# A change to a kernel

A Trainium2 kernel in raw Bass. Each change is traced through the code before it is run; then its result is given, and at the end why.

## The inputs

From the reference program:

~~~python
D_MODEL = 1024
BATCH = 1
SEQ = 1024
DEPTH = 2
N_META = 16
HEAD_DIM = 128
HA = 4
HB = 4
DA = HA * HEAD_DIM
DB = HB * HEAD_DIM
CONV_WIDTH = 4
CHUNK = 64
Q_BLOCK = 128
W_IN_COLS = 4 * DA + 2 * HA + 3 * DB
SSM_WIDTH = D_MODEL
GROUP = 16
N_GROUPS = SSM_WIDTH // GROUP
STATE = 64
D_FF = int(math.ceil(8 * D_MODEL / 3 / 256)) * 256
N_EVEN = (DEPTH + 1) // 2
N_ODD = DEPTH // 2
EPS = 1e-6
kernel_name = "hybrid_deltanet_stickbreak_s5_trunk"
~~~

The reference program's inputs, by name, type and shape:

~~~text
x: float32 [1, 1024, 1024]
meta_tokens: float32 [16, 1024]
norm_mix_pre: float32 [2, 1024]
norm_mix_post: float32 [2, 1024]
norm_ffn_pre: float32 [2, 1024]
norm_ffn_post: float32 [2, 1024]
ffn_w_gate: float32 [2, 1024, 2816]
ffn_w_up: float32 [2, 1024, 2816]
ffn_w_down: float32 [2, 2816, 1024]
hyb_w_in: float32 [1, 1024, 3592]
hyb_conv_w: float32 [1, 4, 1536]
dn_a_log: float32 [1, 4]
dn_dt_bias: float32 [1, 4]
dn_out_norm: float32 [1, 128]
hyb_w_out: float32 [1, 1024, 1024]
ssm_w_in: float32 [1, 1024, 1024]
ssm_lambda_re: float32 [1, 64, 64]
ssm_lambda_im: float32 [1, 64, 64]
ssm_log_step: float32 [1, 64]
ssm_b_re: float32 [1, 64, 64, 16]
ssm_b_im: float32 [1, 64, 64, 16]
ssm_c_re: float32 [1, 64, 16, 64]
ssm_c_im: float32 [1, 64, 16, 64]
ssm_d: float32 [1, 1024]
ssm_w_glu: float32 [1, 1024, 2048]
~~~

## The kernel

This version passes the check below. Parts that the changes do not touch are left out, as marked.

~~~python
from contextlib import ExitStack
import numpy as np
import concourse.bass as bass
from concourse import mybir
F32 = mybir.dt.float32
F32R = mybir.dt.float32r
I32 = mybir.dt.int32
ALU = mybir.AluOpType
ACT = mybir.ActivationFunctionType
P = 128
N_META, SEQ, D = 16, 1024, 1024
T = N_META + SEQ
KT = D // P
HEADS = 4
# ... lines 15 to 21 left out
BLOCKS = (T + P - 1) // P
# ... lines 23 to 41 left out
STREAM = [
# ... lines 43 to 45 left out
    ("w_out_b", 1, [2, 3, 4, 5, 0, 1]),
# ... lines 47 to 60 left out
HB = P // 2
# ... lines 62 to 76 left out
GROUPS_BEFORE = {"gates": 0, "in_proj": 3, "w_out_a": 87, "w_out_b": 93, "ssm_in": 111, "glu_a": 135, "glu_b": 147}
# ... lines 78 to 84 left out
def turn_group(g):
    hd, i = divmod(g, BLOCKS)
    return 3 + hd * (3 + sum(HEAD_GROUPS)) + sum(HEAD_GROUPS[0:i]) + (3 if i > V_AT and hd < HEADS - 1 else 0)
# ... lines 88 to 127 left out
def dn_views(carve):
    v = {"rows": carve(0, T_ROWS), "cols": carve(T_ROWS, BLOCKS, HEADS), "state": carve(1188, 512)}
    for s in range(2):
# ... lines 131 to 135 left out
        pair = lambda i, half: carve(at + 512 * i + 256 * half, HEADS, HB)
        v[s]["x"], v[s]["xt"] = pair(9, 0), pair(9, 1)
        v[s]["m"] = [pair(11, half) for half in range(2)]
        v[s]["p"] = pair(12, 0)
        v[s]["kd"], v[s]["kd_off"] = pair(14, 0), pair(14, 1)
# ... lines 141 to 253 left out
def trunk(nc, xT, wstream, small_in, const_in, s5_in, outT):
    with ExitStack() as ctx:
# ... lines 256 to 294 left out
        psum = ctx.enter_context(nc.psum_tensor("psum", [P, 8, 512], F32))
        bank = [psum[:, i, :] for i in range(8)]
# ... lines 297 to 302 left out
        def over_heads(m):
            return m.rearrange("p (a c) -> p a c", a=1).to_broadcast([P, HEADS, HB])
        half_rows = [slice(0, HB), slice(HB, P)]
        def blocks2(b):
            return b[:, 0:HEADS * HB].rearrange("p (h c) -> p h c", h=HEADS)
        def h4(v):
            return v.rearrange("p (h c) -> p h c", h=HEADS)
# ... lines 310 to 316 left out
        group_done = sem("group_done")
        group_free = sem("group_free")
# ... lines 319 to 325 left out
        nm_high = sem("nm_high")
# ... lines 327 to 333 left out
        glu_mul = sem("glu_mul")
# ... lines 335 to 343 left out
        sk = {k: sem("sb_" + k) for k in (
            "loaded0", "loaded1", "stay_masked", "beta_masked", "z", "stay", "beta", "w", "w_t", "wt_sb", "o", "o_hi", "o_lo")}
# ... lines 346 to 384 left out
        def acc_complete(r, c, half):
            if r == 1:
                return group_free, 6 + GROUPS_BEFORE["w_out_b"] + 6 * (c + 1)
            if r == 3:
                return glu_mul, 3 + 15 + 3 * (c + 1)
# ... lines 390 to 399 left out
        def last_reader(name, i, slot):
# ... lines 401 to 405 left out
            if name == "ssm_in":
                return group_done, GROUPS_BEFORE[name] + (3 * slot + 15 if i else 8 + slot + 1)
            if name == "w_out_b" or (name == "glu_b" and i == 1):
                return group_done, GROUPS_BEFORE[name] + i * 18 + 12 + slot + 1
            at = GROUPS_BEFORE[name] + i * 12
# ... lines 411 to 415 left out
        def _(sp):
# ... lines 417 to 423 left out
            def load_out_weights(m, s):
                sp.dma_start(z["b"][s], s5_set[m][:, N_SET_A:N_SET_ALL]).then_inc(s5[f"b_loaded{s}"], 16)
            def load_u(m):
                if m >= U_BUFS:
                    sp.wait_ge(s5["y"], m - U_BUFS + 1)
                if m < 4:
                    sp.wait_ge(u_stored[m], 16 * 2)
                else:
                    sp.wait_ge(u_moved[m % 2], 16 * (m // 2 - 1))
                sp.dma_start(s5_u_in[m % U_BUFS].rearrange("p g j -> p (g j)"),
                             s5_u[m].rearrange("t (c g) j -> (t c) (g j)", g=GPT)).then_inc(s5[f"u_loaded{m % U_BUFS}"], 16)
            def load_y(m):
                sp.wait_ge(s5["y_stored"], 16 * (m + 2))
                sp.wait_ge(s5["gelu"], m + 1)
                sp.dma_start(z["yh"].rearrange("p (r j) -> p r j", r=CH),
                             s5_y[m].rearrange("(r c) (g j) -> (c g) r j", r=CH, g=GPT)
                             ).then_inc(s5["y_loaded"], 16)
            def copy_toeplitz(m):
                sp.wait_ge(s5["k_stored"], (m + 2) * (16 * CH))
                for t in range(CH):
                    sp.dma_start(s5_set[m][t * G_CH:t * G_CH + G_CH, A_TOEPLITZ:N_SET_ALL].rearrange("c (g w) -> c g w", g=GPT),
                                 s5_k[:, m, :, t * G_CH:t * G_CH + P]).then_inc(s5["t_stored"], 16)
            def s5_first_loads(m):
                load_phases(m)
                load_out_weights(m, m)
                load_u(m)
            def s5_tile(m):
                s = m % 2
                if m + 4 < KT:
                    sp.wait_ge(s5["v"], m + 1)
                    load_win(m + 4)
                if m + 2 < KT:
                    sp.wait_ge(s5["x"], m + 1)
                    load_phases(m + 2)
                if m:
# ... lines 459 to 467 stand in the diff
                a, n = CUTS[c]
                sp.dma_start(first_h[c][:, :, 0:n], xT[:, :, a:a + n]).then_inc(first_loaded[c], 16)
            for at, end in ((C_INCL, C_LEVEL), (C_SEL, N_CONST_USED)):
                sp.dma_start(const[:, at:end], const_in[:, at:end]).then_inc(zeros_written, 16)
            masks = lambda x: x.rearrange("p (l c) -> p l c", c=P)
            for half, r in enumerate(half_rows):
                cols = slice(HB * half, HB * half + HB)
                at, end = C_LEVEL, C_LEVEL + P * (LEVELS - 1)
                sp.dma_start(masks(const[r, at:end])[:, :, 0:HB], masks(const_in[r, at:end])[:, :, cols]
                             ).then_inc(zeros_written, 16)
                sp.dma_start(const[r, end:end + HB], const_in[r, C_ID:C_ID + P][:, cols]).then_inc(zeros_written, 16)
            def by_channel(name, slab):
                return slab.rearrange("(g c) w -> c g w", g=GPT) if name[0:3] == "glu" else slab
            for name, count, slots in STREAM:
                base = first_slab(name)
                def load(i, name=name, slots=slots, base=base, js=range(SLOTS)):
                    for j, slot in list(enumerate(slots))[js.start:js.stop]:
                        n = base + i * len(slots) + j
                        sp.wait_ge(split_done, n + 1)
                        sp.dma_start(stage[:, slot % 2, :], by_channel(name, wstream[n])
                                     ).then_inc(stage_loaded[slot % 2], 16)
                if name == "ssm_in":
                    load(0)
                    sp.wait_ge(s5["set_stored"], 16 * KT + 16)
                    sp.wait_ge(x_ready, 14)
                    load_win(0)
                    load_win(1)
                    load(1, js=range(0, 2))
                    sp.sem_inc(s5["gelu"], 1)
                    sp.wait_ge(x_ready, 18)
                    sp.wait_ge(s5["t_stored"], 16 * CH * KT)
# ... lines 499 to 528 left out
        def _(pool):
# ... lines 530 to 540 left out
                        pool.wait_ge(*last_reader(before, i - 1, slot))
                    elif slot in last_of:
                        pool.wait_ge(*last_reader(*last_of[slot], slot))
                    if name == "glu_a" and j == 3:
                        pool.wait_ge(s5["x"], KT)
                    if name == "in_proj" and before is None and j in (1, 2):
                        pool.wait_ge(x_ready, 4 if j == 1 else 6)
                    per_block = lambda w: w.rearrange("p (k c) -> p k c", c=P)
                    if name == "ssm_in":
                        per_block = lambda w: w.rearrange("p (k c g) -> p k c g", c=G_CH, g=GPT)
                        src = stage[:, h, :].rearrange("p (k g c) -> p k c g", c=G_CH, g=GPT)
                        ones_block = ones.rearrange("p (a c g) -> p a c g", a=1, c=G_CH).to_broadcast([P, KT, G_CH, GPT])
                    else:
                        src, ones_block = per_block(stage[:, h, :]), all_ones
                    pool.tensor_tensor(per_block(w_hi[:, slot, :]), src, ones_block, ALU.mult).then_inc(high_split, 1)
                    pool.wait_ge(high_split, n + 1)
                    pool.tensor_tensor(per_block(w_lo[:, slot, :]), src, per_block(w_hi[:, slot, :]).bitcast(F32),
                                       ALU.subtract).then_inc(split_done, 1)
            all_ones = ones.rearrange("p (a c) -> p a c", a=1).to_broadcast([P, KT, P])
            pool.wait_ge(params_loaded, 32)
            def mask_diagonals():
                sv = sb_views(carve)
                for g in range(HEADS * BLOCKS):
                    q0, nq, nk = query_block(g % BLOCKS)
                    stay, beta = sv["stay"][g % 2][0:nq, q0:nk], sv["beta"][g % 3][0:nq, q0:nk]
                    pool.wait_ge(sk["stay"], g + 1)
                    pool.affine_select(stay, stay, [[-1, nq]], ALU.is_gt, 1.0, base=0, channel_multiplier=1
                                       ).then_inc(sk["stay_masked"], 1)
                    pool.wait_ge(sk["beta"], g + 1)
                    pool.affine_select(beta, beta, [[-1, nq]], ALU.is_gt, 0.0, base=0, channel_multiplier=1
                                       ).then_inc(sk["beta_masked"], 1)
# ... lines 572 to 577 stand in the diff
                elif count > 2:
                    with pool.Fori(1, count) as i:
                        split(name, slots, i, name)
                for slot in slots:
                    last_of[slot] = (name, count - 1)
        @block.tensor
        def _(pe):
            mm = pe.matmul
            def gemm(out, slot, k, xk, cut, first, last, hi=x_hi, lo=x_lo):
                a, n = cut
                wk = slice(k * P, k * P + P)
                mm(out[:, 0:n], w_hi[:, slot, wk], hi[:, xk, a:a + n], start=first, stop=False)
                mm(out[:, 0:n], w_hi[:, slot, wk], lo[:, xk, a:a + n], start=False, stop=False)
                return mm(out[:, 0:n], w_lo[:, slot, wk], hi[:, xk, a:a + n], start=False, stop=last)
            def tile_groups(name, i, group0, js=None):
                _, slots = slots_of(name)
                for j, slot in list(enumerate(slots))[js or slice(None)]:
                    pe.wait_ge(split_done, split_value(name, i, j))
                    for c, cut in enumerate(CUTS):
                        g = group0 + (i * len(slots) + j) * len(CUTS) + c
                        pe.wait_ge(group_free, g + 1)
                        for k in range(KT):
                            last = gemm(bank[(j * len(CUTS) + c) % 6], slot, k, k, cut, k == 0, k == KT - 1)
                        last.then_inc(group_done, 1)
            def halved_gemm(out, slot, cut, piece):
                a, n = cut
                for k in range(KT):
                    if k % 4 == 0:
                        pe.wait_ge(nm_high, 2 * piece + k // 4 + 1)
                    wk = slice(k * P, k * P + P)
                    mm(out[:, 0:n], w_hi[:, slot, wk], x_hi[:, k, a:a + n], start=k == 0, stop=False)
# ... lines 609 to 618 left out
            def cut_groups(name, i, group0, c, places):
                _, slots = slots_of(name)
                for p in places:
                    j = out_tile(c, p)
                    pe.wait_ge(split_done, split_value(name, i, j))
                    pe.wait_ge(group_free, group0 + len(slots) * c + p + 1)
# ... lines 625 to 627 left out
            def glu_groups(name, i, item, pair, c, parts=(0, 1)):
                _, slots = slots_of(name)
                for v in parts:
                    pe.wait_ge(split_done, split_value(name, i, 2 * pair + v))
                    if v == 0:
                        pe.wait_ge(glu_mul, item + 1)
                    for k in range(KT):
                        last = gemm(glu_bank(item, v), slots[2 * pair + v], k, k, LATE_CUTS[c], k == 0, k == KT - 1)
                    last.then_inc(group_done, 1)
            def norm_sum(r, c, m):
                n = cuts_of(r)[c][1]
                e = norm_event(r, c, m)
                sums, sq = sums_of(r, c), first_sq[c] if r == 0 else sq_halves
                if r == 0:
                    if c == 2:
                        pe.wait_ge(nm_normed, 2)
                elif r == 4 and c == 2:
                    pe.wait_ge(act_f32, 12 * PAIRS + 1)
                elif r == 4 and c:
                    pe.wait_ge(nm_resid, 2 * (3 * (r - 1) + c))
                elif r and not m:
                    pe.wait_ge(nm_normed, 2 * (3 * r + c))
                elif r:
                    pe.wait_ge(nm_resid, 2 * (3 * (r - 1) + c + 1))
                planes = KT // 2 if folded(r) else KT
                if folded(r):
                    pe.wait_ge(nm_folded, fold_event(r, c, m) + 1)
                for k in range(planes):
                    if k % 4 == 0 and not folded(r):
                        pe.wait_ge(nm_square, 2 * e + k // 4 + 1)
                    last = mm(sums[:, 0:n], ones, sq[k // 4][:, k % 4, 0:n], start=(k == 0), stop=(k == planes - 1))
                last.then_inc(nm_sum, 1)
# ... lines 660 to 672 left out
                    last = mm(o, zb["m"][1][:, q, :], zb["cc"][1][:, q, :, :], start=False, stop=True)
                last.then_inc(s5["k"], 1)
            def ffn(layer, r):
                name = f"ffn{layer}"
                base = layer * PAIRS
                def hidden(i, c, f, piece=None, between=None):
                    pe.wait_ge(split_done, split_value(name, i, 2 * f + 1))
                    step = (base + i) * 6 + 2 * c + f
                    pe.wait_ge(act_f32, step + 1)
                    for s in (2 * f, 2 * f + 1):
                        if s % 2 and between is not None:
                            norm_sum(*between)
                        if s == 0 and piece is not None:
                            last = halved_gemm(bank[s], s, cuts_of(r)[c], piece)
                            continue
                        for k in range(KT):
                            last = gemm(bank[s], s, k, k, cuts_of(r)[c], k == 0, k == KT - 1)
                    last.then_inc(gu_done, 1)
                def down(i, c):
                    pe.wait_ge(act_ready, (base + i) * 6 + 2 * c + 2)
                    for m in range(KT):
                        if m % 4 == 0:
                            pe.wait_ge(split_done, split_value(name, i, 4 + m // 4))
                        pe.wait_ge(down_free, (base + i) * 24 + c * 8 + m + 1)
                        b = bank[4 + (8 * c + m) % DOWN_BANKS]
                        slot = 4 + m // 4
                        for kk in range(2):
                            last = gemm(b, slot, kk * 4 + m % 4, kk, cuts_of(r)[c], kk == 0, kk == 1, act_hi, act_lo)
                        last.then_inc(down_done, 1)
                def pair(i):
                    for c in range(3):
# ... lines 704 to 714 stand in the diff
                down(0, 1)
                down(0, 2)
                with pe.Fori(1, end - 1) as i:
                    for c in range(3):
                        hidden(i, c, 0)
                        if layer == 0 and c == 1:
                            build_turn(i - 1, 0)
                        hidden(i, c, 1)
                        if layer == 0 and c == 1:
                            build_turn(i - 1, 1)
                    if layer == 0:
                        build_k(i - 1)
                    for c in range(3):
                        down(i, c)
                pair(end - 1)
                down(end - 1, 0)
                down(end - 1, 1)
                hidden(end, 0, 0)
                hidden(end, 0, 1)
                down(end - 1, 2)
                hidden(end, 1, 0)
                down(end, 0)
                hidden(end, 1, 1)
                norm_sum(r + 1, 0, 0)
                hidden(end, 2, 0)
                down(end, 1)
                if r + 1 < 4:
                    norm_sum(r + 1, 0, 1)
                hidden(end, 2, 1)
                norm_sum(r + 1, 1, 0)
                down(end, 2)
                if r + 1 == 4:
                    norm_sum(4, 2, 0)
            pe.wait_ge(params_loaded, 32)
            for c in range(3):
                norm_sum(0, c, 1)
            pe.wait_ge(group_free, 6)
# ... lines 752 to 766 left out
            def in_proj_steps(first, count):
                for at in range(first, first + count):
# ... lines 769 to 772 left out
                    if k == 0:
                        if c == 0:
                            pe.wait_ge(split_done, split_value("in_proj", i, j))
                        pe.wait_ge(group_free, g + 1 if tile == 0 else 6 + g)
# ... lines 777 to 782 left out
            b_p, b_up, b_t, b_s0, b_s1, b_x, b_y, b_z = (
                bank[0], up_bank[:, 0:HEADS * HB], up_bank[:, HEADS * HB:2 * HEADS * HB], *bank[3:8])
            def heads(f):
                for h in range(HEADS):
# ... lines 787 to 827 left out
            def dn_level_p(n, lev):
# ... lines 829 to 836 left out
                if lev == LEVELS - 1:
                    pe.wait_ge(dn["kd"], n + 1)
                    low, high = half_rows
                    for h in range(HEADS):
                        last = mm(o[high, h, :], w["kd_off"][low, h, :], w["x"][low, h, :], start=True, stop=True)
                else:
                    pe.wait_ge(dn["masked"], masked_event(n, lev) + 1)
                    for h in range(HEADS):
# ... lines 845 to 847 left out
            def dn_level_up(n, lev):
# ... lines 849 to 858 left out
                if lev == LEVELS - 1:
                    low, high = half_rows
                    for h in range(HEADS):
                        last = mm(o[low, h, :], w["p"][high, h, :], h4(w["u"])[high, h, HB:P], start=True, stop=True)
                if lev < end and lev < LEVELS - 2:
                    for h in range(HEADS):
                        for r in half_rows:
                            last = mm(o[r, h, :], w["xt"][r, h, :], w["p"][r, h, :], start=True, stop=True)
                if lev == LEVELS - 2:
                    low = half_rows[0]
                    for h in range(HEADS):
                        mm(o[low, h, :], w["xt"][low, h, :], w["p"][low, h, :], start=True, stop=True)
                if lev == min(end, LEVELS - 2):
                    for h in range(HEADS):
# ... lines 873 to 959 left out
            def sb_values(hd):
                pe.wait_ge(sk[f"loaded{hd % 2}"], 48 * (hd // 2 + 1))
                for n, j0 in enumerate(range(0, BLOCKS, 4)):
                    g = value_group(hd) + n
                    if g > 1:
                        pe.wait_ge(sk["wt_sb"], g - 1)
# ... lines 966 to 969 left out
                    last.then_inc(sk["w_t"], 1)
            def sb_scores(g):
                hd, i = divmod(g, BLOCKS)
                q0, nq, nk = query_block(i)
                if i == 0:
                    pe.wait_ge(sk[f"loaded{hd % 2}"], 48 * (hd // 2 + 1))
                if g > 1:
                    pe.wait_ge(sk["beta"], g if i in (0, BLOCKS - 1) else g - 1)
# ... lines 978 to 982 left out
                last.then_inc(sk["z"], 1)
            def sb_turn(g):
                _, nq, nk = query_block(g % BLOCKS)
                pe.wait_ge(sk["w"], g + 1)
                for n, j0 in enumerate(range(0, g % BLOCKS + 1, 4)):
                    t = turn_group(g) + n
                    pe.wait_ge(sk["wt_sb"], t - 1)
                    for j in range(j0, min(j0 + 4, g % BLOCKS + 1)):
                        w = min(P, nk - j * P)
                        last = pe.transpose(bank[4 + t % 2][0:w, j % 4 * P:j % 4 * P + nq],
                                            sv["beta"][g % 3][0:nq, j * P:j * P + w], ident[0:nq, 0:nq])
                    last.then_inc(sk["w_t"], 1)
            def sb_out(g):
                hd, i = divmod(g, BLOCKS)
                _, nq, nk = query_block(i)
                pe.wait_ge(sk["wt_sb"], turn_group(g) + HEAD_GROUPS[i])
                if g > 1:
                    pe.wait_ge(sk["o_lo"], g - 1)
                for j in range(i + 1):
                    w = min(P, nk - j * P)
                    last = mm(bank[6 + g % 2][:, 0:nq], sv["vt"][hd % 2][0:w, j * P:j * P + P],
                              sv["wt"][g % 2][0:w, j, 0:nq], start=(j == 0), stop=(j == i))
                last.then_inc(sk["o"], 1)
            pe.wait_ge(group_free, 6 + GATE_GROUPS + len(CUTS) * N_PROJ)
            sb_values(0)
            sb_scores(0)
            sb_scores(1)
            for g in range(HEADS * BLOCKS):
                sb_turn(g)
                if g + 2 < HEADS * BLOCKS:
                    sb_scores(g + 2)
                sb_out(g)
                if g % BLOCKS == V_AT and g // BLOCKS < HEADS - 1:
                    sb_values(g // BLOCKS + 1)
            pe.wait_ge(dn["out"], 2)
            pe.wait_ge(sk["o_lo"], HEADS * BLOCKS)
            tile_groups("w_out_a", 0, GROUPS_BEFORE["w_out_a"])
            g0 = GROUPS_BEFORE["w_out_b"]
            cut_groups("w_out_b", 0, g0, 0, range(6))
            for c in (1, 2):
# ... lines 1023 to 1029 stand in the diff
                    pe.wait_ge(split_done, split_value("ssm_in", i, j))
                    g = GROUPS_BEFORE["ssm_in"] + 12 * i + 4 * c + j
                    pe.wait_ge(group_free, g + 1)
                    if (i, j) == (0, 0):
                        halved_gemm(bank[4 * c % 6], 0, CUTS[c], 6 + c).then_inc(group_done, 1)
                        continue
                    for k in range(KT):
                        last = gemm(bank[(4 * c + j) % 6], j, k, k, CUTS[c], k == 0, k == KT - 1)
                    last.then_inc(group_done, 1)
            def ssm_late(hs):
                for h in hs:
                    j, c = divmod(h, 3)
                    if c == 0:
                        pe.wait_ge(split_done, split_value("ssm_in", 1, j))
                    if h > 1:
                        pe.wait_ge(group_free, 6 + GROUPS_BEFORE["ssm_in"] + 12 + h - 1)
                    for k in range(KT):
                        last = gemm(bank[6 + h % 2], j, k, k, CUTS[c], k == 0, k == KT - 1)
                    last.then_inc(group_done, 1)
            ssm_piece(0, 0, (0, 1))
            norm_sum(2, 1, 1)
            ssm_piece(0, 0, (2,))
            norm_sum(2, 2, 0)
            ssm_piece(0, 0, (3,))
            ssm_piece(0, 1, (0,))
            norm_sum(2, 2, 1)
            ssm_piece(0, 1, (1, 2, 3))
            ssm_piece(0, 2)
            z = s5_views(carve)
            def s5_states(m):
                win = z["win"][m % 4]
                pe.wait_ge(s5[f"win_loaded{m % 4}"], 16 * (m // 4 + 1))
# ... lines 1062 to 1100 left out
            pe.wait_ge(group_free, 6 + GROUPS_BEFORE["ssm_in"] + 12)
# ... lines 1102 to 1109 left out
            s5_states(3)
            ssm_late((7, 8))
            s5_outputs(2)
            s5_states(4)
            ssm_late((9,))
            s5_outputs(3)
            ssm_late((10,))
            s5_states(5)
            ssm_late((11,))
            s5_outputs(4)
            s5_states(6)
            s5_outputs(5)
            pe.wait_ge(group_free, 6 + GROUPS_BEFORE["glu_a"])
            glu_steps((2,), range(0, 2))
            s5_states(7)
            s5_outputs(6)
            glu_steps((2,), range(2, 4))
            pe.wait_ge(s5["v_read"], KT + 1)
            glu_steps((0, 1), range(0, 4))
            s5_outputs(KT - 1)
            glu_steps((0, 1, 2), range(4, 6))
            pe.wait_ge(s5["y_sb"], KT + 1)
            glu_steps((5,), range(0, 6))
            glu_steps((0, 1, 2, 5), range(6, 7))
            glu_steps((0, 1, 2), range(7, 8))
            for t in range(3, 5):
                glu_groups("glu_a", 0, t, t // 3, t % 3)
            glu_steps((5,), range(7, 8))
            for t in range(9):
                glu_groups("glu_b", 0, 6 + t, t // 3, t % 3)
            for c in range(3):
# ... lines 1141 to 1147 stand in the diff
        def _(act):
            A = nc.scalar.activation
            eps_col = sb_eps[:, 0:1]
            ch = Chain(act, act_chain_sem)
            stream_in = [xT, xT, resid[0], resid[1], resid[2]]
            stream_out = [None, resid[0], resid[1], resid[2], outT]
            def norm_load(r, c):
                a, n = cuts_of(r)[c]
                if r == 4 and c == 2:
                    act.wait_ge(nm_stored[0], 16 * 7)
                elif r == 0:
                    pass
                elif c == 2:
                    act.wait_ge(x_ready, 2 * (3 * r + 1))
                elif r > 0:
                    act.wait_ge(x_ready, 2 * (3 * (r - 1) + (3 if c == 0 else 2)))
                act.dma_start(nv["h"][c % 2][:, :, 0:n], stream_in[r][:, :, a:a + n]).then_inc(nm_loaded[c % 2], 16)
            def norm_square(r, c, m):
                a, n = cuts_of(r)[c]
                e = norm_event(r, c, m)
                sq = first_sq[c] if r == 0 else sq_halves
                if r == 0:
                    act.wait_ge(first_loaded[c], 16)
                x = first_h[c][:, :, 0:n] if r == 0 else nv["h"][c % 2][:, :, 0:n] if m else acc[:, :, a:a + n]
                if r == 0 and c == 2:
                    act.wait_ge(nm_sum, 1)
                elif r:
                    act.wait_ge(nm_sum, e)
                for half in range(2):
                    ks = slice(4 * half, 4 * half + 4)
                    if r and not m:
# ... lines 1179 to 1208 left out
            for _i in range(6):
                act.sem_inc(group_free, 1)
# ... lines 1211 to 1232 left out
            for c, (a, n) in enumerate(CUTS):
# ... lines 1234 to 1236 left out
                A(ga[0:4, at:at + n], bank[3 + c][0:4, 0:n], ACT.Identity, bias=small[0:4, DT_BIAS:DT_BIAS + 1]
                  ).then_inc(group_free, 1)
# ... lines 1239 to 1241 left out
            def conv_tiles(i):
                for s in range(4):
# ... lines 1244 to 1246 left out
                    for c, (a, n) in enumerate(CUTS):
                        act.wait_ge(group_done, GATE_GROUPS + 3 * u + c + 1)
                        A(cb[par][:, 3 + a:3 + a + n], bank[(3 * s + c) % 6][:, 0:n], ACT.Copy).then_inc(group_free, 1)
# ... lines 1250 to 1254 left out
            def plain_tiles(tiles, func, scale=1.0):
                for u in tiles:
# ... lines 1257 to 1259 left out
                    for c, (a, n) in enumerate(CUTS):
                        act.wait_ge(group_done, GATE_GROUPS + 3 * u + c + 1)
                        last = A(po[par][:, a:a + n], bank[(3 * s + c) % 6][:, 0:n], func, scale=scale)
                        last.then_inc(group_free, 1)
                    act.wait_ge(group_free, 6 + GATE_GROUPS + 3 * u + 3)
# ... lines 1265 to 1269 left out
            act.wait_ge(group_free, 6 + GATE_GROUPS)
# ... lines 1271 to 1338 left out
            b_p, b_up, b_t, b_s0, b_s1, b_x, b_y, b_z = (
                bank[0], up_bank[:, 0:HEADS * HB], up_bank[:, HEADS * HB:2 * HEADS * HB], *bank[3:8])
# ... lines 1341 to 1343 left out
            def filled_evac(group):
# ... lines 1345 to 1351 left out
                A(filled_out[u % 2][:, a:a + n], (bank[c] if tile == 0 else fill_bank)[:, 0:n], ACT.Copy
                  ).then_inc(group_free, 1)
                if c == len(CUTS) - 1:
                    act.wait_ge(group_free, 6 + g + 1)
# ... lines 1356 to 1360 left out
            A(v["cols"][:, 0:8, :], bank[6].rearrange("p (a b) -> p a b", b=64)[:, :, 0:HEADS], ACT.Copy)
            A(v["cols"][:, 8, :], bank[7][:, 0:HEADS], ACT.Copy).then_inc(cols_ready, 1)
# ... lines 1363 to 1403 left out
            def dn_o_scale(n):
                w = v[n % 2]
                act.wait_ge(dn["o"], n + 1)
                for h in range(HEADS):
# ... lines 1408 to 1479 left out
            def load_head(hd):
                for m, x in ((SV, "v"), (SQ, "q"), (SK, "k")):
                    act.dma_start(sv[x][hd % 2], proj[m + hd][:, FRONT:T_ROWS]).then_inc(sk[f"loaded{hd % 2}"], 16)
# ... lines 1483 to 1495 left out
            def sb_value_evac(hd):
                for n, j0 in enumerate(range(0, BLOCKS, 4)):
                    act.wait_ge(sk["w_t"], value_group(hd) + n + 1)
                    r, w = (slice(0, P), 4 * P) if n < 2 else (slice(0, TAIL), P)
                    A(sv["vt"][hd % 2][r, j0 * P:j0 * P + w], bank[4 + (value_group(hd) + n) % 2][r, 0:w], ACT.Copy
                      ).then_inc(sk["wt_sb"], 1)
            def sb_gates(g):
# ... lines 1503 to 1505 left out
                act.wait_ge(sk["z"], g + 1)
                if g > 1:
                    act.wait_ge(sk["w"], g - 1)
                A(sv["stay"][g % 2][0:nq, 0:nk], z, ACT.Sigmoid, scale=-1.0).then_inc(sk["stay"], 1)
                if g > 2:
                    act.wait_ge(sk["w_t"], turn_group(g - 3) + HEAD_GROUPS[(g - 3) % BLOCKS])
                A(sv["beta"][g % 3][0:nq, 0:nk], z, ACT.Sigmoid).then_inc(sk["beta"], 1)
            def sb_evac(g):
                i = g % BLOCKS
                nq = query_block(i)[1]
                if g > 1:
                    act.wait_ge(sk["o"], g - 1)
                for n, j0 in enumerate(range(0, i + 1, 4)):
# ... lines 1519 to 1521 left out
                    act.wait_ge(sk["w_t"], t + 1)
                    A(sv["wt"][g % 2][k, j0:j0 + nj, 0:nq],
                      bank[4 + t % 2][k, 0:nj * P].rearrange("p (j q) -> p j q", j=nj)[:, :, 0:nq], ACT.Copy
                      ).then_inc(sk["wt_sb"], 1)
            def sb_high(g):
                q0, nq, _ = query_block(g % BLOCKS)
                act.wait_ge(sk["o"], g + 1)
                A(x_hi[:, HEADS + g // BLOCKS, q0:q0 + nq], bank[6 + g % 2][:, 0:nq], ACT.Copy).then_inc(sk["o_hi"], 1)
# ... lines 1530 to 1532 left out
            for g in range(HEADS * BLOCKS):
                sb_evac(g)
                if g + 2 < HEADS * BLOCKS:
                    sb_gates(g + 2)
                    if (g + 2) % BLOCKS == BLOCKS - 1 and g // BLOCKS < HEADS - 2:
# ... lines 1538 to 1542 left out
                if g % BLOCKS == V_AT and g // BLOCKS < HEADS - 1:
                    sb_value_evac(g // BLOCKS + 1)
            act.wait_ge(sk["o_lo"], HEADS * BLOCKS)
            norm_load(1, 0)
            norm_load(1, 1)
            def w_out_a():
                for s in range(2):
                    for c, (a, n) in enumerate(CUTS):
                        act.wait_ge(group_done, GROUPS_BEFORE["w_out_a"] + 3 * s + c + 1)
                        A(acc[:, s, a:a + n], bank[3 * s + c][:, 0:n], ACT.Copy).then_inc(group_free, 1)
            def w_out_b(c, places):
                a, n = CUTS[c]
                for p in places:
                    act.wait_ge(group_done, GROUPS_BEFORE["w_out_b"] + 6 * c + p + 1)
                    A(acc[:, 2 + out_tile(c, p), a:a + n], bank[p][:, 0:n], ACT.Copy).then_inc(group_free, 1)
            w_out_a()
            w_out_b(0, range(6))
            norm_square(1, 0, 0)
            w_out_b(1, (0, 1))
            norm_root(1, 0, 0)
            w_out_b(1, (2, 3))
            norm_square(1, 0, 1)
            norm_store(1, 0)
            w_out_b(1, (4, 5))
# ... lines 1567 to 1569 left out
            w_out_b(2, (0, 1))
            norm_root(1, 1, 0)
            norm_load(1, 2)
            w_out_b(2, (2, 3))
            norm_square(1, 1, 1)
            norm_store(1, 1)
            w_out_b(2, (4, 5))
# ... lines 1577 to 1579 left out
            def ffn(layer, r):
                base = layer * PAIRS
                gate, f = ffn_views(carve)
                def step(i, st, first=False):
                    a, n = cuts_of(r)[st // 2]
                    at = (base + i) * 6 + st
                    act.wait_ge(gu_done, at + 1)
                    act.wait_ge(act_f32, at + 1)
                    A(gate[st % 2][:, 0:n], bank[2 * (st % 2)][:, 0:n], ACT.Silu).then_inc(silu_done, 1)
                    act.wait_ge(act_f32, at + 3)
                    if not first:
                        act.wait_ge(down_done, (base + i - 1) * 24 + 8 * (st // 2 + 1) + 1)
                    A(act_hi[:, st % 2, a:a + n], f[st % 2][:, 0:n], ACT.Copy).then_inc(act_high, 1)
# ... lines 1593 to 1609 left out
                step(0, 0, True)
                norm_root(r, 2, 0)
                step(0, 1, True)
                norm_square(r, 2, 1)
                step(0, 2, True)
# ... lines 1615 to 1621 left out
                for st in (3, 4, 5):
                    step(0, st, True)
                if layer == 0:
# ... lines 1625 to 1629 left out
                    with act.Fori(1, end - 1) as i:
                        for st in range(6):
                            step(i, st)
# ... lines 1633 to 1636 left out
                    for st in range(3):
                        step(end - 1, st)
# ... lines 1639 to 1645 left out
                    for st in range(3, 6):
                        step(end - 1, st)
                else:
                    norm_load(r + 1, 0)
                    norm_load(r + 1, 1)
                    with act.Fori(1, end) as i:
                        for st in range(6):
                            step(i, st)
                for st in (0, 1, 2):
                    step(end, st)
                norm_square(r + 1, 0, 0)
                step(end, 3)
                norm_root(r + 1, 0, 0)
                step(end, 4)
                if r + 1 == 4:
# ... lines 1661 to 1663 left out
                    step(end, 5)
# ... lines 1665 to 1675 left out
                step(end, 5)
# ... lines 1677 to 1682 left out
            def ssm_evac(i, c, js):
                a, n = CUTS[c]
                for j in js:
                    g = GROUPS_BEFORE["ssm_in"] + 4 * c + j
                    act.wait_ge(group_done, g + 1)
                    A(u_third(j, c), bank[(4 * c + j) % 6][:, 0:n].rearrange("p (j s) -> p j s", s=CH),
                      ACT.Copy).then_inc(group_free, 1)
                    if c == 2:
                        act.wait_ge(group_free, 6 + g + 1)
                        act.dma_start(s5_u[j].rearrange("s c j -> c s j"), u_steps(j)).then_inc(u_stored[j], 16)
            def ssm_late_evac(hs):
                for h in hs:
                    j, c = divmod(h, 3)
                    a, n = CUTS[c]
                    g = GROUPS_BEFORE["ssm_in"] + 12 + h
# ... lines 1698 to 1700 left out
                    A(u_third(4 + j, c), bank[6 + h % 2][:, 0:n].rearrange("p (j s) -> p j s", s=CH),
                      ACT.Copy).then_inc(group_free, 1)
                    if c == 2:
                        act.wait_ge(group_free, 6 + g + 1)
# ... lines 1705 to 1780 left out
            def glu_sigmoid(items):
                for t in items:
                    n = LATE_CUTS[t % 3 if t < 15 else (t - 15) // 3][1]
                    act.wait_ge(group_done, GROUPS_BEFORE["glu_a"] + 2 * t + 2)
                    act.wait_ge(glu_mul, t + 2)
# ... lines 1786 to 1811 left out
        def _(dve):
# ... lines 1813 to 1865 left out
            for s_, k_ in ((act_f32, 2), (down_free, DOWN_BANKS), (conv_done, 2), (glu_mul, 3), (proj_out, 2)):
# ... lines 1867 to 1889 left out
            with dve.Fori(0, 3) as i:
                ch.enter(i, 0, 12)
                for s in range(4):
                    u, par = 4 * i + s, s % 2
                    dve.wait_ge(group_free, 6 + GATE_GROUPS + 3 * u + 3)
# ... lines 1895 to 2015 left out
            b_p, b_up, b_t, b_s0, b_s1, b_x, b_y, b_z = (
                bank[0], up_bank[:, 0:HEADS * HB], up_bank[:, HEADS * HB:2 * HEADS * HB], *bank[3:8])
# ... lines 2018 to 2023 left out
            def per_head(f):
                for h in range(HEADS):
                    last = f(h, slice(h * P, h * P + P))
                return last
            def dn_expo(n):
# ... lines 2029 to 2033 left out
                V.tensor_tensor(w["ecol"], h4(b_y)[:, :, P - 1], v["cols"][:, n, 0:HEADS], sub).then_inc(dn["expo"], 1)
# ... lines 2035 to 2225 left out
            def sb_weights(g):
# ... lines 2227 to 2229 left out
                dve.wait_ge(sk["stay_masked"], g + 1)
                ch(V.tensor_tensor_scan(rev, rev, rev, 1.0, mul, ALU.min))
                ch.sync()
                dve.wait_ge(sk["beta_masked"], g + 1)
                V.tensor_tensor(beta[0:nq, 0:nk - 1], beta[0:nq, 0:nk - 1], stay[0:nq, 1:nk], mul).then_inc(sk["w"], 1)
            def sb_low(g):
                q0, nq, _ = query_block(g % BLOCKS)
                dve.wait_ge(sk["o_hi"], g + 1)
                V.tensor_tensor(x_lo[:, HEADS + g // BLOCKS, q0:q0 + nq], bank[6 + g % 2][:, 0:nq],
                                x_hi[:, HEADS + g // BLOCKS, q0:q0 + nq].bitcast(F32), sub).then_inc(sk["o_lo"], 1)
            sb_weights(0)
            sb_weights(1)
            for g in range(HEADS * BLOCKS):
                if g + 2 < HEADS * BLOCKS:
# ... lines 2244 to 2246 left out
                    dn_low(g - 2)
            square_fold(1, 0, 0)
            for c in range(2):
                norm_post(1, c)
                square_fold(1, c, 1)
                norm_pre(1, c)
                square_fold(1, c + 1, 0)
                if c == 0:
                    norm_low(1, c)
            def ffn(layer, r):
                base = layer * PAIRS
                gate, f = ffn_views(carve)
                def step_product(i, st):
                    n = cuts_of(r)[st // 2][1]
                    at = (base + i) * 6 + st
                    dve.wait_ge(silu_done, at + 1)
                    V.tensor_tensor(f[st % 2][:, 0:n], gate[st % 2][:, 0:n], bank[2 * (st % 2) + 1][:, 0:n], mul
                                    ).then_inc(act_f32, 1)
                def step_low(i, st):
                    a, n = cuts_of(r)[st // 2]
                    at = (base + i) * 6 + st
                    dve.wait_ge(act_high, at + 1)
                    V.tensor_tensor(act_lo[:, st % 2, a:a + n], f[st % 2][:, 0:n],
                                    act_hi[:, st % 2, a:a + n].bitcast(F32), sub).then_inc(act_ready, 1)
                def step(i, st):
                    step_product(i, st)
                    step_low(i, st)
                def add_down(i, c, first=False, tiles=range(KT)):
                    a, n = cuts_of(r)[c]
                    for m in tiles:
                        dve.wait_ge(down_done, (base + i) * 24 + 8 * c + m + 2)
# ... lines 2278 to 2283 stand in the diff
                step_low(0, 0)
                norm_post_scale(r, 2, 0)
                norm_post_add(r, 2, 0)
                step(0, 1)
                norm_post_scale(r, 2, 1)
                norm_post_add(r, 2, 1)
                square_fold(r, 2, 1)
                step(0, 2)
                norm_pre(r, 2)
                norm_low(r, 2)
                step(0, 3)
                dve.wait_ge(down_free, base * 24 + DOWN_BANKS + KT)
                for st in (4, 5):
                    step(0, st)
                for c in (1, 2):
                    add_down(0, c, True)
                if layer == 0:
                    for x in zb["cc"]:
                        ch(V.memset(x, 0.0))
                    ch.sync()
                    with dve.Fori(1, end - 1) as i:
                        ch.enter(i, 1, BUILD_MARKS)
                        for st in range(6):
                            step(i, st)
                            if st == 0:
                                build_in(i - 1)
                            if st == 1:
                                build_out(i - 1)
                            if st == 2:
                                build_phases(i - 1)
                            if st == 5:
                                build_k(i - 1)
                        for c in range(3):
                            add_down(i, c)
# ... lines 2318 to 2330 stand in the diff
                add_down(end - 1, 2)
                step(end, 2)
                add_down(end, 0)
                if folded(r + 1):
                    square_fold(r + 1, 0, 0)
                step(end, 3)
                norm_post(r + 1, 0)
                step_product(end, 4)
                add_down(end, 1, tiles=range(0, 2))
                step_low(end, 4)
                add_down(end, 1, tiles=range(2, 6))
                if folded(r + 1):
                    square_fold(r + 1, 0, 1)
                add_down(end, 1, tiles=range(6, KT))
                if r + 1 == 4:
                    step(end, 5)
                    add_down(end, 2, tiles=range(0, 3))
                    norm_post_scale(4, 1, 0)
                    add_down(end, 2, tiles=range(3, 6))
                    norm_post_add(4, 1, 0)
                    add_down(end, 2, tiles=range(6, KT))
                    norm_post_scale(4, 1, 1)
                    norm_post_add(4, 1, 1)
                    norm_post(4, 2)
                    return
                norm_pre(r + 1, 0)
                step_product(end, 5)
                square_fold(r + 1, 1, 0)
                step_low(end, 5)
                add_down(end, 2, tiles=range(0, 3))
                norm_low(r + 1, 0, (0,))
                add_down(end, 2, tiles=range(3, 6))
                norm_low(r + 1, 0, (1,))
                add_down(end, 2, tiles=range(6, KT))
# ... lines 2365 to 2465 left out
            def glu_product(items):
                for t in items:
# ... lines 2468 to 2471 left out
                    V.tensor_tensor(acc[:, m, a:a + n], glu_bank(t, 0)[:, 0:n], gate[t % 2][:, 0:n], mul
                                    ).then_inc(glu_mul, 1)
# ... lines 2474 to 2486 left out
def kernel(**inputs):
# ... lines 2488 to 2495 left out
    def ffn_slabs(layer):
        gate, up = slabs(f["ffn_w_gate"][layer]), slabs(f["ffn_w_up"][layer])
        down = f["ffn_w_down"][layer].reshape(PAIRS, 2, P, 2, 512).transpose(0, 3, 2, 1, 4).reshape(PAIRS, 2, P, 1024)
# ... lines 2499 to 2503 left out
    da = HEADS * HD
# ... lines 2505 to 2529 left out
    for h in range(HEADS):
# ... lines 2531 to 2555 left out
~~~

## The check

Each version is built for the chip and then run in the instruction-level simulator with its race detector on. The run must end, and the outputs must be finite and agree with the reference within bounds. A version can fail by a data race, a semaphore race, a deadlock, NaN or inf, wrong values, a read of memory that it has not written, or a refusal by the build. The simulator fills memory that was never written with NaN and refuses most reads of bytes that still belong to an earlier tile.

## Change 1, to the kernel above

~~~diff
--- before.py
+++ after.py
@@ -459,9 +459,10 @@
                     load_y(m - 1)
                 if m + 2 < KT:
                     sp.wait_ge(s5["y"], m + 1)
-                    load_out_weights(m + 2, s)
                 if m and m + 3 < KT:
                     load_u(m + 3)
+                if m + 2 < KT:
+                    load_out_weights(m + 2, s)
             sp.dma_start(const[:, 0:2 * P], const_in[:, 0:2 * P]).then_inc(params_loaded, 16)
             sp.dma_start(small[:], small_in).then_inc(params_loaded, 16)
             for c in (1, 2):
@@ -572,6 +573,7 @@
             for name, count, slots in STREAM:
                 if name == "w_out_b":
                     mask_diagonals()
+                    pool.wait_ge(sk["o_lo"], HEADS * BLOCKS)
                 split(name, slots, 0, None)
                 if count == 2:
                     split(name, slots, 1, name)
@@ -704,11 +706,11 @@
                         hidden(i, c, 0)
                         hidden(i, c, 1)
                 end = PAIRS - 1
-                hidden(0, 0, 0, 3 * r)
-                norm_sum(r, 2, 0)
-                hidden(0, 0, 1)
+                hidden(0, 0, 0, 3 * r, between=(r, 1, 1))
+                hidden(0, 0, 1, between=(r, 2, 0))
                 hidden(0, 1, 0, 3 * r + 1)
-                hidden(0, 1, 1, between=(r, 2, 1))
+                hidden(0, 1, 1)
+                norm_sum(r, 2, 1)
                 down(0, 0)
                 hidden(0, 2, 0, 3 * r + 2)
                 hidden(0, 2, 1)
@@ -1023,7 +1025,8 @@
                 cut_groups("w_out_b", 0, g0, c, (0, 1))
                 norm_sum(1, c - 1, 0)
                 cut_groups("w_out_b", 0, g0, c, (2, 3, 4, 5))
-                norm_sum(1, c - 1, 1)
+                if c == 1:
+                    norm_sum(1, 0, 1)
             ffn(0, 1)
             def ssm_piece(i, c, tiles=range(4)):
                 for j in tiles:
@@ -1141,7 +1144,7 @@
                 for pair in range(3):
                     item = 15 + 3 * c + pair
                     glu_groups("glu_b", 1, item, pair, c)
-                    if c and pair != 1:
+                    if c and (pair == 0 or (c, pair) == (1, 2)):
                         norm_sum(3, c - 1, pair // 2)
             ffn(1, 3)
         @block.scalar
@@ -2278,6 +2281,13 @@
                         o, src = acc[:, m, a:a + n], bank[4 + (8 * c + m) % DOWN_BANKS][:, 0:n]
                         last = V.tensor_copy(o, src) if first else V.tensor_tensor(o, o, src, add)
                         last.then_inc(down_free, 1)
+                def steps_and_first_down(i):
+                    for st in range(5):
+                        step(i, st)
+                    step_product(i, 5)
+                    add_down(i, 0, tiles=range(0, 2))
+                    step_low(i, 5)
+                    add_down(i, 0, tiles=range(2, KT))
                 end = PAIRS - 1
                 step_product(0, 0)
                 norm_low(r, 1)
@@ -2318,13 +2328,10 @@
                     ch.leave(end - 2)
                 else:
                     with dve.Fori(1, end - 1) as i:
-                        for st in range(6):
-                            step(i, st)
-                        for c in range(3):
+                        steps_and_first_down(i)
+                        for c in (1, 2):
                             add_down(i, c)
-                for st in range(6):
-                    step(end - 1, st)
-                add_down(end - 1, 0)
+                steps_and_first_down(end - 1)
                 add_down(end - 1, 1)
                 step(end, 0)
                 step(end, 1)
~~~

### Trace

1. Inventory of the diff.
 - SP `s5_tile`: `load_out_weights(m + 2, s)` moves behind `load_u(m + 3)`; touches `z["b"][s]`, `b_loaded`, `u_loaded`.
 - Pool: a wait `sk["o_lo"] >= HEADS * BLOCKS` before the `w_out_b` split.
 - PE `ffn` head: `norm_sum(r,1,1)` now sits between banks 0 and 1 of `hidden(0,0,0)`, `norm_sum(r,2,0)` between banks 2 and 3 of `hidden(0,0,1)`, and `norm_sum(r,2,1)` after `hidden(0,1,1)`.
 - PE `w_out_b` loop: `norm_sum(1,1,1)` leaves the end of c = 2.
 - PE `glu_b` loop: `norm_sum(3,1,1)` leaves the end of c = 2.
 - DVE: new `steps_and_first_down`, used in layer 1's loop and for pair `end - 1`.

2. SP order: can `load_u(m + 3)` hold back weights that something it needs is waiting for? For m = 1..4 it loads tiles 4..7. At m = 3, tile 6 waits `u_moved[0] >= 32`, which needs late groups 6 to 8. PE issues `ssm_late((7, 8))` before `s5_outputs(2)`. At m = 4, tile 7 needs group 11, issued before `s5_outputs(4)`, while SP has already waited for `s5["y"] >= 5`. The delayed weights serve outputs 5 and 6, later still. The slot wait `s5["y"] >= m + 1` still precedes the overwrite of `z["b"][s]`. No cycle appears in the printed order.

3. Pool wait: 4 * 9 = 36 increments. `sb_low(g)` gives one for each of 36 g. Does attention need a Pool action after this point? Its Pool work is `mask_diagonals()`, wholly before the wait, and PE reaches `w_out_a` only after the same value. The semaphore reaches 36 and the wait passes.

4. Count of norm sums. For r = 1: (1,0,0), (1,0,1), (1,1,0) in the loop, then (1,1,1), (1,2,0), (1,2,1) in `ffn`. For r = 3, `(pair == 0 or (c, pair) == (1, 2))` leaves (3,0,0), (3,0,1), (3,1,0), then the same three. Each sum appears once and in the old order, so the `nm_sum` values keep their meaning.

5. Deadlock at the head of `ffn`? ACT's `norm_square(r,2,0)` needs the sum (r,1,1), issued before `hidden(0,0,0)` ends, and ACT needs `gu_done` only afterwards in `step(0, 0, True)`. `norm_root(r,2,0)` needs the sum now inside `hidden(0,0,1)`, whose `act_f32 >= base * 6 + 2` is met by the seed of 2. `hidden(0,1,1)` needs four, given by `step_product(0,1)`, which needs `norm_root(r,2,0)` but not the sum (r,2,1). No cycle is visible.

6. Waits that left with the moved `norm_sum(1,1,1)`. It contains
 `pe.wait_ge(nm_resid, 2 * (3 * (r - 1) + c + 1))`, value 4, and
 `pe.wait_ge(nm_folded, fold_event(r, c, m) + 1)`.
 `square_fold(1, c, 1)` for c = 1 follows ACT's `norm_square(1, 1, 1)`, and ACT issues that after `w_out_b(2, (0, 1))` and `w_out_b(2, (2, 3))`. The old PE therefore learned that banks 0 to 3 of cut 2 had been copied out before `hidden(0,0,0)` began. What now tells PE that for bank 0?

7. The first writer is `halved_gemm(bank[s], s, cuts_of(r)[c], piece)` with s = 0, reached before `between`, which runs only when `s % 2`. The reader is ACT in `w_out_b(2, (0, 1))`, p = 0: `A(acc[:, 2 + out_tile(c, p), a:a + n], bank[p][:, 0:n], ACT.Copy).then_inc(group_free, 1)`. It is group 93 + 12 = 105 (zero-based), so its completion makes `group_free` 6 + 106 = 112.

8. PE's `group_free` waits in `cut_groups(..., 2, ...)` are 93 + 12 + p + 1: 106 for p = 0, 111 for p = 5. The value 111 means 105 evacuations, groups 0 to 104, the last of cut 1. Value 112 is not waited for by any printed line before `ffn(0, 1)`.

9. Do the waits in `hidden(0,0,0)` cover it?
 - `act_f32 >= 1`: seeded with 2 by DVE long before.
 - `split_done`: Pool's slot reuse goes through `last_reader("w_out_b", ...)`, which returns `group_done`, PE's own completion and not ACT's copy.
 - `nm_high >= 7` and 8, piece 3: the high halves of (1, cut 0). The incrementing line is left out. DVE has `norm_low(1, 0)`, which takes those high halves, before `norm_post(1, 1)`; the latter needs `norm_root(1, 1, 0)`. If ACT makes the high halves, they fit the omitted lines 1567-1569, before `w_out_b(2, (0, 1))`. Placing them in 1577-1579 would put them after `norm_square(1,1,1)`, which needs the residual from DVE's later `norm_post(1,1)`: a cycle in the passing kernel. They do not cover group 105.
 
10. Does the remaining `norm_sum(1, 1, 0)` cover it? It needs `norm_square(1,1,0)`, which reads `acc` of cut 1 and so comes after `w_out_b(1, (4, 5))`, yet before `norm_root(1, 1, 0)`. Only the omitted 1567-1569 lie there, ahead of the cut 2 copies. `nm_normed >= 8` concerns cut 0's normalisation, also earlier. Neither reaches group 105.

11. Could in-order TensorE help? Order among matmuls says nothing about ACT's read. The Trainium skill's PSUM page states that a TensorE write and a ScalarE read of one bank and quadrant at once is a collision, and that engines need a semaphore by bank. Here bank 0 is rewritten (`start=k == 0`) with no visible edge from the copy. Lines 609-618, the end of `halved_gemm`, are left out, but they follow the first matmul into bank 0 and cannot order it. Banks 1 to 3 come after the `between` sum, so they keep their edge. Banks 4 and 5 are first written by `down(0,0)` after `act_ready`, which follows ACT's copies.

12. Layer 1: `glu_b` loses the same kind of fence before `hidden(0,0,0)` at r = 3. `glu_bank` is left out, so which bank is exposed there stays undecided.

13. DVE helper: steps 0 to 4, product 5, two down tiles, low 5, six tiles. That is again one product and one low per step and 8 tiles. `down(i, 0)` needs `act_ready` only for steps 0 and 1, and PE issues it after all `hidden`, whose last gate is `act_f32` at step 3's product. ACT's step 5 needs product 5, already issued. Counts of `act_f32`, `act_ready` and `down_free` are unchanged.

14. Weighing: schedule moves on SP, Pool and DVE close. The removed fence leaves PE's bank 0 write in `ffn(0, 1)` unordered with ACT's copy of w_out_b cut 2, place 0. The copy will usually be done in time, so values may look right, but an order-based race detector is expected to report it. The residual doubt is an omitted wait in the split path. Forecast: a data race on PSUM bank 0.

Verdict before the run: it fails with a data race (chance of passing: 22 in 100).

### Result

The version failed with a data race.

~~~text
PsumBankConflict: PSUM bank conflict (core 0): PE WRITE(psum) and the earlier Activation READ(psum) both use PSUM bank 0, partitions 0-31, and nothing orders them: the earlier instruction is Activation instruction #647 and engine PE is only synchronized with Activation instructions through #645.
Prior Instruction I-13415 : ACT Activation wait:S[group_done]>=106 out=[dt.float32@area_set+6936:[[19264, 128], [1, 344]]] in=[dt.float32@psum_set:[[4096, 128], [1, 344]], 0, 1, 0] func=ActivationFunctionType.Copy  update:S[group_free]++1
Current Instruction I-5618 :  PE Matmult wait:S[nm_high]>=7 out=[dt.float32@psum_set:[[4096, 128], [1, 352]]] in=[dt.float32r@x_hi_set:[[8320, 128], [1, 352]], dt.float32r@w_hi_set:[[6144, 128], [1, 128]]] start_tensor_calc=True stop_tensor_calc=False tile_size=(128, 128) tile_position=(0, 0) 
~~~

## Trying a fix

Steps 6 to 10 found this: Activation #647, with `group_done` >= 106, is step 7's place 0 copy, while PE is synchronized only through #645. The Matmult with `nm_high` >= 7 starts `halved_gemm`. Bank 0 needs `group_free` >= 112; step 12's twin at r = 3 likely needs the `glu_mul` count for item 22.

~~~diff
--- before.py
+++ after.py
@@ -707,4 +707,8 @@
                         hidden(i, c, 1)
                 end = PAIRS - 1
+                if layer == 0:
+                    pe.wait_ge(group_free, 6 + GROUPS_BEFORE["w_out_b"] + 12 + 1)
+                else:
+                    pe.wait_ge(glu_mul, 3 + 15 + 8)
                 hidden(0, 0, 0, 3 * r, between=(r, 1, 1))
                 hidden(0, 0, 1, between=(r, 2, 0))
~~~

The value 112 includes group 105, so PE's first write to bank 0 follows ACT's copy; `norm_sum(1, 1, 1)` still guards banks 1 to 3. ACT reaches that copy without the moved sum, so no cycle arises. At r = 3 the value 26 is the seed of 3 plus products 0 to 22. The risk is there: `glu_bank` and the product order are left out, so a bank held by item 23 or a blocked product remains possible. Chance of passing: 70 in 100.

The patched version passed the check.

The pass confirms that the `group_free` wait cures the reported race: PE now learns of the copy before its first write. The `glu_mul` wait was not tested alone, and its item 22 is a guess at the left-out `glu_bank`, so its need is not proven and it may order more than needed; that layer 1 is ordered with it in place rests on the pass alone. PE gives up entering `ffn` ahead of that copy and, in layer 1, ahead of product 22. The patched version was not run on a chip.

## Why change 1 failed

The deciding rule is the Trainium skill's on PSUM: a TensorE write and a ScalarE read of one bank and quadrant need a semaphore. Before the change the `nm_folded` wait in the moved sum supplied it, since the fold follows ACT's `norm_square(1, 1, 1)`, which comes after the copies of banks 0 to 3. The bodies of `folded` and `square_fold` are left out, so that edge is read from the order of the printed calls. A chip would be exposed to `PSUM_COLLISION` or a lost product whenever the copy runs late; whether its timing does so was not tested.

The trace in hindsight. Steps 6 to 8 decided it, and they hold: the removed fence, group 105 and the values 111 against 112 recount correctly. Step 9 rested on the left-out increment of `nm_high`; the message settles it, since a matmul that has waited for that semaphore still knows ACT only through #645. Step 11's claim that banks 1 to 3 keep their edge agrees with the pass, since in layer 0 the patched version adds a wait for bank 0's copy and nothing for the other three. Step 12 left layer 1 open because `glu_bank` is not printed. The patched version adds a `glu_mul` wait of 26 there, but no message shows that layer 1 failed. It leaves the SP, Pool and DVE edits untouched, so its pass agrees with steps 2, 3 and 13.

To carry over. When a sum or other block is moved later on TensorE, list the waits inside it and check, for each PSUM bank written before its new place, that another wait covers the last ScalarE or VectorE access to that bank. Compare the highest value still waited for on that access's semaphore with the value that its increment produces; where it falls short, look for a wait on what a later compute instruction of the same engine, or one that depends on it, signals.
